# A change to a kernel

A Trainium2 kernel in raw Bass. Each change is traced through the code before it is run; then its result is given, and at the end why.

## The inputs

From the reference program:

~~~python
D_MODEL = 1024
BATCH = 1
SEQ = 1024
DEPTH = 1
DEC_BATCH = 8
DEC_SEQ = 4
PAST_LEN = 8192
PAGE_SIZE = 128
PLE_DIM = 256
GDN_WIDTH = D_MODEL // 2
GDN_HEAD_DIM = 128
GDN_HEADS = GDN_WIDTH // GDN_HEAD_DIM
GDN_QKV_DIM = 3 * GDN_WIDTH
GDN_CONV = 4
GDN_CHUNK = 64
SC_WIDTH = D_MODEL - GDN_WIDTH
SC_CONV = 3
D_FF = 4 * D_MODEL
EPS = 1e-6
OFF_QKV = 0
OFF_A = OFF_QKV + GDN_QKV_DIM
OFF_B = OFF_A + GDN_HEADS
OFF_Z = OFF_B + GDN_HEADS
OFF_SC_B = OFF_Z + GDN_WIDTH
OFF_SC_C = OFF_SC_B + SC_WIDTH
OFF_SC_H = OFF_SC_C + SC_WIDTH
IN_DIM = OFF_SC_H + SC_WIDTH
kernel_name = "hymba_gdn_shortconv_decode_step"
_drawn_inputs = setup_inputs
def setup_inputs(seed: int = 0) -> dict:
    key = jax.random.key(seed)
    ks = jax.random.split(key, 24)
    f32 = jnp.float32
    nrm = lambda k_, shape, scale: jax.random.normal(k_, shape, f32) * scale
    gain = lambda k_, shape: 1.0 + 0.02 * jax.random.normal(k_, shape, f32)
    a_init = jax.random.uniform(ks[10], (DEPTH, GDN_HEADS), f32, 1.0, 16.0)
    dt = jnp.exp(jax.random.uniform(ks[11], (DEPTH, GDN_HEADS), f32, np.log(1e-3), np.log(1e-1)))
    return {
        "x_prompt": nrm(ks[0], (BATCH, SEQ, D_MODEL), 1.0),
        "x_sample": nrm(ks[1], (DEC_BATCH, DEC_SEQ, D_MODEL), 1.0),
        "state_gdn_conv": nrm(ks[2], (DEPTH, DEC_BATCH, GDN_CONV - 1, GDN_QKV_DIM), 1.0),
        "state_gdn": nrm(ks[3], (DEPTH, DEC_BATCH, GDN_HEADS, GDN_HEAD_DIM, GDN_HEAD_DIM), 0.3),
        "state_sc_conv": nrm(ks[4], (DEPTH, DEC_BATCH, SC_CONV - 1, SC_WIDTH), 1.0),
        "p_prompt": nrm(ks[5], (DEPTH, BATCH, SEQ, PLE_DIM), 1.0),
        "p_sample": nrm(ks[6], (DEPTH, DEC_BATCH, DEC_SEQ, PLE_DIM), 1.0),
        "norm_mix": gain(ks[7], (DEPTH, D_MODEL)),
        "w_in": nrm(ks[8], (DEPTH, D_MODEL, IN_DIM), D_MODEL ** -0.5),
        "w_conv_qkv": nrm(ks[9], (DEPTH, GDN_CONV, GDN_QKV_DIM), GDN_CONV ** -0.5),
        "a_log": jnp.log(a_init),
        "dt_bias": dt + jnp.log(-jnp.expm1(-dt)),
        "w_gdn_norm": gain(ks[12], (DEPTH, GDN_HEAD_DIM)),
        "w_conv_sc": nrm(ks[13], (DEPTH, SC_CONV, SC_WIDTH), SC_CONV ** -0.5),
        "w_out": nrm(ks[14], (DEPTH, D_MODEL, D_MODEL), D_MODEL ** -0.5),
        "norm_mlp": gain(ks[15], (DEPTH, D_MODEL)),
        "w_up": nrm(ks[16], (DEPTH, D_MODEL, D_FF), D_MODEL ** -0.5),
        "w_down": nrm(ks[17], (DEPTH, D_FF, D_MODEL), D_FF ** -0.5),
        "norm_ple": gain(ks[18], (DEPTH, D_MODEL)),
        "w_ple_gate": nrm(ks[19], (DEPTH, D_MODEL, D_MODEL), D_MODEL ** -0.5),
        "w_ple_proj": nrm(ks[20], (DEPTH, PLE_DIM, D_MODEL), PLE_DIM ** -0.5),
        "norm_f": gain(ks[21], (D_MODEL,)),
    }
def setup_inputs(seed=0):
    import zlib
    import numpy as np
    out = dict(_drawn_inputs(seed))
    spreads = {}
    factors = {'w_gdn_norm': 8.0, 'norm_mlp': 3.749, 'norm_ple': 8.0, 'norm_f': 2.747}
    for name, (base, spread) in spreads.items():
        noise = np.random.default_rng([zlib.crc32(name.encode()), seed]).standard_normal(out[name].shape)
        drawn = base * np.exp(spread * noise) if base else spread * noise
        out[name] = jnp.asarray(drawn.astype(out[name].dtype))
    for name, factor in factors.items():
        out[name] = (out[name] * factor).astype(out[name].dtype)
    return out
~~~

## The kernel

This version passes the check below. Parts that the changes do not touch are left out, as marked.

~~~python
import concourse.bass as bass
from concourse import mybir
from contextlib import ExitStack
P = 128
D = 1024
KD = D // P
TP = 1024
NB = 8
NT = 4
TS = NB * NT
T = TP + TS
TH = T // 3
# ... lines 13 to 16 left out
NQ = QKV // P
SCW = D - GW
NSC = SCW // P
CW = 4
SW = 3
PAD = CW - 1
SEG = PAD + NT
PRE = PAD + TP + NB * SEG
# ... lines 25 to 41 left out
U_QKV, U_V, U_Z, U_SC, U_OUT = 1, 1 + 2 * H, 1 + NQ, 1 + NQ + NSC, 1 + NQ + 4 * NSC
# ... lines 43 to 81 left out
class Signals:
    def __init__(self, sem):
# ... lines 84 to 101 left out
        self.mm_done = sem("mm_done")
        self.evacuated = sem("evacuated")
# ... lines 104 to 107 left out
        self.chain = sem("chain")
# ... lines 109 to 111 left out
        self.state_put = sem("state_put")
        self.conv_step = sem("conv_step")
        self.silu_made = sem("silu_made")
        self.state_saved = sem("state_saved")
# ... lines 116 to 178 left out
        self.ab_mm = sem("ab_mm")
        self.ab_kept = sem("ab_kept")
# ... lines 181 to 205 left out
        self.r_chain = sem("r_chain")
# ... lines 207 to 212 left out
def trunk(nc, x_p, x_s, st_qkv, st_gdn, st_sc, p_p, p_s, norm_mix, w_in, w_cq, a_log, dt_bias, w_gn, w_cs,
# ... lines 214 to 217 left out
    MUL, ADD, SUB, MAX, MIN = ALU.mult, ALU.add, ALU.subtract, ALU.max, ALU.min
# ... lines 219 to 229 left out
    with ctx:
        def sb(name, shape, dt=f32, scope=ctx):
            return scope.enter_context(nc.sbuf_tensor(name, shape, dt))
        def sem(name):
            return ctx.enter_context(nc.semaphore(name))
        act_hi = sb("act_hi", [P, KD, T], f32r)
        act_lo = sb("act_lo", [P, KD, T], f32r)
# ... lines 237 to 241 left out
        r_b = sb("r_b", [P, T])
# ... lines 243 to 257 left out
        qkv = sb("qkv", [P, NQ, T], scope=mixer)
# ... lines 259 to 265 left out
        pre = [sb(f"pre{i}", [P, PRE], scope=mixer) for i in range(2)]
# ... lines 267 to 280 left out
        st_O = sb("st_O", [P, NQ, PAD * (NB + 1)], scope=mixer)
# ... lines 282 to 298 left out
        st_T = sb("st_T", [P, NQ, PAD * NB], scope=first)
# ... lines 300 to 315 left out
        S = sb("S", [P, H, P], scope=mixer)
# ... lines 317 to 319 left out
        u_hi = [sb(f"u_hi{i}", [P, FC, T], f32r, scope=tail) for i in range(2)]
        u_lo = [sb(f"u_lo{i}", [P, FC, T], f32r, scope=tail) for i in range(2)]
        xres = sb("xres", [P, KD, T], scope=tail)
        ssq = sb("ssq", [P, T], scope=tail)
        tm = [sb(f"tm{i}", [P, TH], scope=tail) for i in range(2)]
        sq = [sb(f"sq{i}", [P, TH], scope=tail) for i in range(2)]
        tail.close()
        late = ExitStack()
        qkv_room = sb("qkv_room", [P, NQ, T], scope=late)
        x_col = [sb(f"x_col{i}", [P, T], scope=late) for i in range(2)]
        late.close()
        ple = ExitStack()
        p_hi = sb("p_hi", [P, KP, T], f32r, scope=ple)
        p_lo = sb("p_lo", [P, KP, T], f32r, scope=ple)
        p_tok = [sb(f"p_tok{t}", [P, PLE], scope=ple) for t in range(NTT + 1)]
        gate = sb("gate", [P, H, T], scope=ple)
        y_tok = [sb(f"y_tok{i}", [P, D], scope=ple) for i in range(3)]
        ple.close()
        pg = [ctx.enter_context(nc.psum_tensor(f"pg{i}", [P, 512], f32)) for i in range(3)]
# ... lines 339 to 347 left out
        sm = Signals(sem)
# ... lines 349 to 352 left out
        def cols(n):
            return slice(n * TH, (n + 1) * TH)
# ... lines 355 to 360 left out
        def samples(ap):
            return ap[:, PAD + TP:PRE].rearrange("p (b s) -> p b s", s=SEG)
        def sample_cv(ap):
            return samples(ap)[:, :, 0:NT]
# ... lines 365 to 379 left out
                MLP_ORDER.append(("up", _c + 1))
            MLP_ORDER.append(("down", _c))
        LAST_TILES = (range(0, 2), range(2, 5), range(5, NTT + 1))
        def last_product(hf, g):
            return (g // 3, g % 3) if hf == 0 else (g % 4, g // 4)
        WIDE = 2 * P
# ... lines 386 to 392 stand in the diff
        A, R = bk[0:3], bk[3:5]
        def chunk(c):
            return slice(c * P, (c + 1) * P)
        def unit_kind(b):
            if b < U_Z:
                return "kqv"[(b - U_QKV) // H], (b - U_QKV) % H
# ... lines 399 to 438 left out
        def sample_heads(a):
            return qkv[:, a * H:(a + 1) * H, TP:T]
        def by_head():
            return pre[1][:, PAD:PAD + TP].rearrange("p (h i m) -> p h i m", h=H, m=TS)
        def placed():
            pitch = pre[1][:, :].ap[0][0]
            return bass.AP(pre[1], PAD, [[pitch, P], [TS * NB, H], [TS + NT, NB], [1, NT]])
        def by_token(ap):
            return ap.rearrange("p (h b t) -> p h b t", h=H, t=NT)
# ... lines 448 to 455 left out
        def _(sp):
# ... lines 457 to 461 left out
            def load_in(b):
                if b < U_OUT:
                    load_w(b, 0, win_v[:, :, offset(b):offset(b) + P], KD)
                else:
                    x = b - U_OUT
                    load_w(b, 0, wout_v[:, :, x * P:(x + 1) * P], KD)
            for t in range(NTT + 1):
                src = x_p[0, t * P:(t + 1) * P, :] if t < NTT else x_s.rearrange("b t d -> (b t) d")
                sp.dma_start(x_tok[t][0:tokens(t), :], src).then_inc(x_loaded[t], 16)
                if t == 0:
                    sp.dma_start(n_mix[:, :], norm_mix[0].rearrange("(k p) -> p k", p=P),
# ... lines 473 to 481 stand in the diff
            load(dtb[:, :], dt_bias.to_broadcast([P, H]))
            for w in range(CW):
                load(cq_w[:, :, w], w_cq[0, w].rearrange("(j p) -> p j", p=P))
            load_in(U_QKV + 1)
            for w in range(SW):
                load(cs_w[:, :, w], w_cs[0, w].rearrange("(j p) -> p j", p=P))
# ... lines 488 to 491 left out
            for b in range(U_QKV + 2, U_F + 2):
                load_in(b)
# ... lines 494 to 496 left out
            def load_xcol(x, j):
                for b in range(4):
                    f = slice(j * P + 32 * b, j * P + 32 * b + 32)
                    dst = x_col[x][32 * b:32 * b + 32, :]
                    sp.dma_start(dst[:, 0:TP].rearrange("i (q j) -> i q j", j=32),
                                 x_p[0, :, f].rearrange("(q i) j -> i q j", i=32)).then_inc(xcol_in[x], 16)
                    sp.dma_start(dst[:, TP:T], x_s.rearrange("b t d -> (b t) d")[:, f]).then_inc(xcol_in[x], 16)
            def load_y(half, part, count):
                sp.wait_ge(sm.y_spilled, 16 * (NSC - 1))
                sp.wait_ge(sm.r_vec, 4 * (count - 1))
                for i in range(NSC - 1):
                    sp.dma_start(qkv[:, 2 * H + i, part], y_dram[i * P:(i + 1) * P, part]).then_inc(yt_loaded[half], 16)
            for k, c, l, a, e in PLAN:
                if k == "begin":
# ... lines 511 to 515 left out
                    load_in(U_F + 2)
                elif k == "y" and c == 1 and l == 4:
                    sp.wait_ge(sm.chain, CHAIN_G)
                    sp.wait_ge(sm.state_put, NQ)
# ... lines 520 to 522 left out
                elif k == "s_kk" or k == "s_xt" or k == "s_y":
# ... lines 524 to 527 left out
                    sp.dma_start(oc_p[0, 0, :, f], flat(buf)[0:PAD, :]).then_inc(sm.states_out, 16)
                    sp.dma_start(oc_s[0, :, :, f].rearrange("b w f -> (b w) f"),
                                 flat(buf)[PAD:PAD * (NB + 1), :]).then_inc(sm.states_out, 16)
                elif k == "vturn" and c == 0:
# ... lines 532 to 541 left out
                    sp.dma_start(qkv[:, H:2 * H, TP:T], z_dram[:, :, TP:T].rearrange("h p t -> p h t")) \
# ... lines 543 to 554 left out
                if k == "kturn":
# ... lines 556 to 558 left out
                    sp.dma_start(qkv[:, H:2 * H, chunk(c)], z_dram[:, :, chunk(c)].rearrange("h p t -> p h t")) \
                        .then_inc(zc_in[c % 2], 16)
                if k == "vturn" and c == NTT - 2:
                    load_y(0, slice(0, TP - 2 * P), NTT - 2)
                if k == "sum" and c == NTT - 1:
                    load_y(1, slice(TP - 2 * P, T), NTT)
# ... lines 565 to 568 left out
                for b, n in thirds(a, e):
                    if n == 2 and b + 3 < U_OUT + 2:
                        load_in(b + 3)
# ... lines 572 to 590 left out
            for hf in range(2):
# ... lines 592 to 596 left out
                if hf == 0:
                    sp.wait_ge(sm.mm_done, 12 * U_PLE)
# ... lines 599 to 609 left out
        def _(pe):
            mm, turn = nc.tensor.matmul, nc.tensor.transpose
            def products(bank, terms):
                for i, (w, a) in enumerate(terms):
                    last = mm(pg[bank][:, 0:TH], w, a, start=i == 0, stop=i == len(terms) - 1)
                return last
            def group(b, p, q, s, bank, terms):
                if 12 * b + q - 2 * s > 0:
                    pe.wait_ge(sm.evacuated, twelfths(b, p, q - 2 * s))
                products(bank, terms).then_inc(sm.mm_done, s)
            def panel_ready(b, p):
                pe.wait_ge(sm.w_lo_made, at(b + 1, p, 2))
            def parts(slot, kt, d, hi, lo, n):
                wh = w_hi[slot][:, :, :].rearrange("p (k d) m -> p k d m", k=kt)
                wl = w_lo[slot][:, :, :].rearrange("p (k d) m -> p k d m", k=kt)
                out = []
                for k in range(kt):
                    out += [(wh[:, k, d, :], hi[:, k, cols(n)]), (wh[:, k, d, :], lo[:, k, cols(n)]),
# ... lines 628 to 638 stand in the diff
                for d in range(per):
                    for n in range(3):
                        if ready is not None and d == 0:
                            pe.wait_ge(*ready(n))
                        if banks_out is not None and d == 0:
                            pe.wait_ge(sm.evacuated, banks_out[n])
                        s = 4 // per
                        group(b, p, (3 * d + n) * s, s, n, parts(b % 2, kt, d, hi, lo, n))
# ... lines 647 to 649 left out
            for t in range(NTT + 1):
# ... lines 651 to 655 left out
                        pe.wait_ge(sm.xw_made, i - 3)
                    for k in range(4):
                        f = slice((4 * hf + k) * P, (4 * hf + k + 1) * P)
                        last = turn(bk[i % 4][:, k * P:k * P + n], x_tok[t][0:n, f], ident[0:n, 0:n])
                    last.then_inc(sm.x_turned, 1)
                if t in (4, 7):
# ... lines 662 to 669 stand in the diff
            for j in range(NSC):
# ... lines 671 to 682 stand in the diff
            mm(bk[1][:, :], ones[:, :], AT[1][:, :, :], start=True, stop=True)
            mm(bk[2][:, 0:TS], ones[0:TS, :], X[0][0:TS, 0, 0:TS], start=True, stop=True).then_inc(sm.r_chain, 1)
            pe.wait_ge(sm.ab_kept, 3)
            for t in range(NTT + 1):
                last = turn(bk[3][0:tokens(t), t * AB:(t + 1) * AB], qkv[0:AB, 0, t * P:t * P + tokens(t)],
                            ident[0:AB, 0:AB])
            last.then_inc(sm.ab_turned, 1)
            first_group(2)
# ... lines 691 to 694 left out
            for b in range(U_QKV + 1, U_F):
                unit(b, 0, KD, act_hi, act_lo, then=row_turn if b == U_F - 2 else None)
                if b == U_F - 3:
                    pe.wait_ge(sm.chain, CHAIN_LOG_A)
                    pe.wait_ge(sm.masks_made, MASKS)
                    pe.wait_ge(sm.r_chain, 9)
# ... lines 701 to 704 left out
            def fill(a, e):
                for i in range(a, e):
# ... lines 707 to 709 left out
                    if r == 0:
                        if n == 0:
                            panel_ready(b, 0)
                        pe.wait_ge(sm.evacuated, 12 * b + 4 * n - 8)
                    k, r = divmod(r, 3)
                    w = (w_hi, w_hi, w_lo)[r][b % 2][:, k, :]
                    last = mm(pg[n][:, 0:TH], w, (act_hi, act_lo, act_hi)[r][:, k, cols(n)],
                              start=k == 0 and r == 0, stop=k == KD - 1 and r == 2)
                    if k == KD - 1 and r == 2:
                        last.then_inc(sm.mm_done, 4)
# ... lines 720 to 723 left out
            def old_state(c):
# ... lines 725 to 729 left out
                per_head(lambda h, v: mm(obank(c)[:, v], S[:, h, :], qkv[:, h, chunk(c)], start=h == 0, stop=False)) \
# ... lines 731 to 739 left out
            for k, c, l, a, e in PLAN:
                x = c % 2
                s = c // 2 % 2
                if k == "kk":
# ... lines 744 to 751 left out
                    per_head(lambda h, v: mm(A[x][:, v], qkv[:, H + h, chunk(c)], qkv[:, H + h, chunk(c)],
                                             start=True, stop=True)).then_inc(sm.kk_mm, 1)
                elif k == "kq":
# ... lines 755 to 757 left out
                    per_head(lambda h, v: mm(A[2][:, v], qkv[:, H + h, chunk(c)], qkv[:, h, chunk(c)],
# ... lines 759 to 803 left out
                elif k == "vturn":
# ... lines 805 to 809 left out
                    per_head(lambda h, v: turn(A[x][:, v], qkv[:, 2 * H + h, chunk(c)], ident[:, :])) \
                        .then_inc(sm.vt_mm, 1)
                elif k == "into" and c > 0:
                    pe.wait_ge(sm.s_updated, 4 * c)
                    per_head(lambda h, v: mm(R[1][:, v], qkv[:, H + h, chunk(c)], S[:, h, :], start=True, stop=True)) \
# ... lines 815 to 923 left out
            def out_unit(x, i):
                b = U_OUT + x
                panel_ready(b, i)
                for n in range(3):
                    group(b, i, 4 * n, 4, n, parts(b % 2, KD, 0, act_hi, act_lo, n))
            panel_ready(U_OUT, 0)
# ... lines 930 to 932 left out
            for n in range(3):
                pe.wait_ge(sm.evacuated, 12 * U_OUT + 4 * n - 8)
                for i, k in enumerate(MIX_ORDER):
                    pe.wait_ge(sm.mix_lo_d, KD * n + i + 1)
                    terms = ((w_hi, act_hi), (w_hi, act_lo), (w_lo, act_hi))
                    for r, (w, m) in enumerate(terms):
                        last = mm(pg[n][:, 0:TH], w[U_OUT % 2][:, k, :], m[:, k, cols(n)],
                                  start=i == r == 0, stop=i == KD - 1 and r == 2)
                last.then_inc(sm.mm_done, 4)
# ... lines 942 to 945 left out
            def sum_squares():
                for n in range(3):
                    last = mm(bk[n][:, 0:TH], ones[:, :], ssq[:, cols(n)], start=True, stop=True)
                last.then_inc(sm.rms_mm, 1)
            def mlp_sums():
                pe.wait_ge(sm.ssq_added, 2 + 3 * KD)
                pe.wait_ge(sm.evacuated, 12 * U_MLP)
# ... lines 953 to 967 left out
            for kind, c in MLP_ORDER:
                u = up_unit(c) if kind == "up" else down_unit(c)
                if kind == "up" and c == 0:
                    for i in range(FC // 2):
                        for x in range(2):
                            unit(u + x, i, KD, act_hi, act_lo, lambda n: (sm.split_lo, KD * (n + 1)),
                                 then=mlp_sums if i == x == 0 else None)
                elif kind == "up":
                    pe.wait_ge(sm.evacuated, 12 * u - 2)
                    with pe.Fori(0, FC // 2) as i:
                        for x in range(2):
                            unit(u + x, i, KD, act_hi, act_lo, lambda n: (sm.split_lo, KD * (n + 1)))
# ... lines 980 to 984 left out
            for hf in range(2):
                u = U_PLE + 5 * hf
                for i in range(2):
                    for x in range(2):
                        unit(u + x, i, KD, act_hi, act_lo, lambda n: (sm.split_lo, 3 * KD + KD * (n + 1)),
# ... lines 990 to 1012 left out
            panel_ready(b, 0)
            for g in range(12):
                d, n = last_product(1, g)
                group(b, 0, g, 1, g % 3, parts(b % 2, KP, d, p_hi, p_lo, n))
# ... lines 1017 to 1021 left out
        def _(act):
            def op(out, in_, func, **kw):
                return nc.scalar.activation(out, in_, func, **kw)
            def split_w(b, p):
                if isinstance(p, int) and b + 2 * p == 2:
                    act.wait_ge(sm.ab_mm, 3)
                elif b >= 2:
                    act.wait_ge(sm.mm_done, twelfths(b - 1, p, 0))
                act.wait_ge(raw_in[b % 2], at(16 * (b // 2 + 1), p, 16))
                act.wait_ge(sm.consts_made, 3)
                op(w_hi[b % 2][:, :, :], w_raw[b % 2][:, :, :], ACT.Copy).then_inc(sm.w_hi_made, 1)
            def unit_done(b, p):
                if b + 2 + (2 * p if isinstance(p, int) else 0) < N_UNITS:
                    split_w(b + 2, p)
# ... lines 1036 to 1042 left out
                    .then_inc(sm.x_squared, 1)
            act.wait_ge(sm.consts_made, 3)
            for t in range(NTT + 1):
                n = tokens(t)
                for hf in range(2):
                    i = 2 * t + hf
# ... lines 1049 to 1056 stand in the diff
                square(t)
            act.wait_ge(sm.x_squared, NTT + 1)
            op(r_tok[:, :], r_tok[:, :], ACT.Sqrt, scale=1.0 / D, bias=eps[:, 0:1]).then_inc(sm.r_chain, 1)
            act.wait_ge(sm.st_turned, 1)
            op(st_T[:, :, :], bk[4][:, 0:288].rearrange("p (j b) -> p j b", j=NQ), ACT.Copy).then_inc(sm.st_ready, 1)
            op(sc_T[:, :, :], bk[4][:, 288:352].rearrange("p (j b) -> p j b", j=NSC), ACT.Copy) \
                .then_inc(sm.st_ready, 1)
            split_w(2, 0)
            act.wait_ge(sm.r_chain, 6)
            op(r_b[:, 0:512], bk[0][:, :], ACT.Copy).then_inc(sm.r_chain, 1)
            op(r_b[:, 512:TP], bk[1][:, :], ACT.Copy).then_inc(sm.r_chain, 1)
            op(r_b[:, TP:T], bk[2][:, 0:TS], ACT.Copy).then_inc(sm.r_chain, 1)
            act.wait_ge(sm.ab_turned, 1)
            op(ab_tokens()[:, 0:NTT, :], bk[3][:, 0:NTT * AB].rearrange("p (t c) -> p t c", t=NTT), ACT.Copy) \
                .then_inc(sm.ab_copied, 1)
            op(ab_tokens()[0:TS, NTT, :], bk[3][0:TS, NTT * AB:NPAR * AB], ACT.Copy).then_inc(sm.ab_copied, 1)
            def silu_unit(b):
                act.wait_ge(sm.conv_step, 4 * b)
                j, y = feature(b), cv[(b - 1) % 2]
                op(qkv[:, j, 0:TP], y[:, 0:TP], ACT.Silu)
                op(qkv[:, j, TP:T].rearrange("p (b t) -> p b t", t=NT), sample_cv(y), ACT.Silu) \
# ... lines 1078 to 1080 left out
            for b in range(U_QKV, U_F):
                unit_done(b, 0)
                if b == U_QKV:
# ... lines 1084 to 1087 left out
                    act.wait_ge(sm.chain, CHAIN_ABS)
                    op(t_b[:, :, :], t_b[:, :, :], ACT.Exp, scale=-1.0).then_inc(sm.ab_exp, 1)
                silu_unit(b)
                if b == U_F - 3:
# ... lines 1092 to 1100 left out
                    act.wait_ge(sm.chain, CHAIN_G)
# ... lines 1102 to 1106 left out
            def before_sum(c):
# ... lines 1108 to 1111 left out
                op(comb[:, :, :], qkv[:, 0:H, chunk(c)], ACT.Square, scale=float(P) * EPS ** 0.5) \
# ... lines 1113 to 1117 left out
            def mixed(i, n):
                k = MIX_ORDER[i]
                if k < H:
# ... lines 1121 to 1123 left out
                    src = qkv[:, k, cols(n)]
                elif k < KD - 1:
# ... lines 1126 to 1128 left out
                    src = qkv[:, H + k, cols(n)]
                else:
                    act.wait_ge(sm.y_made, 3 * (NSC - 1) + n + 1)
                    src = cv[1][:, cols(n)]
                op(act_hi[:, k, cols(n)], src, ACT.Copy).then_inc(sm.mix_hi, 1)
            log_exp()
            for k, c, l, a, e in PLAN:
# ... lines 1136 to 1178 left out
                elif k == "vturn":
                    act.wait_ge(sm.vt_mm, c + 1)
                    act.wait_ge(sm.sk_step, 2 * c + 2)
                    for h in range(H):
                        op(qkv[:, 2 * H + h, chunk(c)], A[x][:, h * P:(h + 1) * P], ACT.Copy, scale=sqk[:, c, h:h + 1]) \
# ... lines 1184 to 1195 left out
                elif k == "sum":
                    act.wait_ge(sm.op_mm, c + 1)
                    op(qkv[:, 0:H, chunk(c)], heads(obank(c)), ACT.Copy).then_inc(sm.o_kept, 1)
# ... lines 1199 to 1208 left out
                elif k == "mix":
                    act.wait_ge(sm.mm_done, 12 * (U_OUT - 1) + 4 * c + 4)
# ... lines 1211 to 1252 left out
                for b, n in thirds(a, e):
# ... lines 1254 to 1259 left out
                    if name == "z" and n == 2:
                        act.wait_ge(sm.evacuated, 12 * b + 12)
                        op(cv[i % 2][:, 0:T], cv[i % 2][:, 0:T], ACT.Silu).then_inc(sm.z_silu, 1)
# ... lines 1263 to 1266 left out
            def rms(scale_count):
# ... lines 1268 to 1271 left out
                for n in range(3):
                    act.wait_ge(sm.rms_log, 3 * scale_count)
                    op(r_b[:, cols(n)], r_b[:, cols(n)], ACT.Exp, scale=-0.5).then_inc(sm.rms_ready, 1)
# ... lines 1275 to 1281 left out
            def out_pair(i):
                last = isinstance(i, int)
                for x in range(2):
# ... lines 1285 to 1287 left out
                    for n in range(3):
# ... lines 1289 to 1291 left out
                        act.wait_ge(sm.evacuated, twelfths(b, i, 4 * n + 4))
# ... lines 1293 to 1295 left out
                        op(sq[g % 2][:, :], x_flat[:, ds(i * 2 * T + x * T + n * TH, TH)], ACT.Square) \
# ... lines 1297 to 1304 left out
            for kind, c in MLP_ORDER:
                u = up_unit(c) if kind == "up" else down_unit(c)
                if kind == "up":
                    with act.Fori(0, FC // 2) as i:
                        for x in range(2):
                            for n in range(3):
                                g = 3 * x + n
                                base = ups + g + 1
                                act.wait_ge(sm.evacuated, twelfths(u + x, i, 4 * n + 4))
# ... lines 1314 to 1316 left out
                                if c >= 2 and n == 0:
                                    act.wait_ge(sm.mm_done, 12 * (down_unit(c - 2) + 4))
                                act.wait_ge(sm.consts_made, 3)
                                op(u_hi[c % 2][:, ds(2 * i + x, 1), cols(n)].rearrange("p a t -> p (a t)"),
# ... lines 1321 to 1327 left out
                else:
                    for i in range(2):
                        for x in range(2):
                            for g in range(6):
                                act.wait_ge(sm.evacuated, twelfths(u + x, i, 2 * g + 2))
                                act.wait_ge(sm.ssq_added, at(3 * KD + 6 * x + g + 1, i, 12))
                                op(sq[g % 2][:, :], xres[:, 4 * i + 2 * x + g // 3, cols(g % 3)], ACT.Square) \
# ... lines 1335 to 1355 left out
            def p_high():
# ... lines 1357 to 1361 left out
                for k in range(KP):
                    op(p_hi[:, k, TP:T], bk[4][:, k * TS:(k + 1) * TS], ACT.Copy).then_inc(sm.p_hi_made, 1)
            for hf in range(2):
                u = U_PLE + 5 * hf
                def gates(i):
                    for x in range(2):
                        for n in range(3):
                            act.wait_ge(sm.evacuated, twelfths(u + x, i, 4 * n + 4))
                            act.wait_ge(sm.consts_made, 3)
                            op(gate[:, ds(2 * i + x, 1), cols(n)].rearrange("p a t -> p (a t)"),
# ... lines 1372 to 1377 left out
                for g in range(12):
# ... lines 1379 to 1382 left out
                    op(sq[g % 2][:, :], xres[:, k, cols(n)], ACT.Square).then_inc(sm.sq_made, 1)
                    act.wait_ge(sm.sq_made, 6 * KD + 12 * hf + g + 1)
                    op(xres[:, k, cols(n)], xres[:, k, cols(n)], ACT.Copy, scale=n_fin[:, k:k + 1]) \
# ... lines 1386 to 1392 left out
        def _(dve):
            tt, ts_, stt = nc.vector.tensor_tensor, nc.vector.tensor_scalar, nc.vector.scalar_tensor_tensor
            def split_w(b, p):
                dve.wait_ge(sm.w_hi_made, at(b + 1, p, 2))
                if isinstance(p, int) and b + 2 * p == 0:
                    tt(w_hi[0][:, :, 2 * H:AB], w_raw[0][:, :, 0:2 * H], w_hi[0][:, :, 0:2 * H].bitcast(f32), SUB) \
                        .then_inc(sm.w_lo_made, 1)
                    return
                tt(w_lo[b % 2][:, :, :], w_raw[b % 2][:, :, :], w_hi[b % 2][:, :, :].bitcast(f32), SUB) \
                    .then_inc(sm.w_lo_made, 1)
            def unit_done(b, p):
                if b + 2 + (2 * p if isinstance(p, int) else 0) < N_UNITS:
                    split_w(b + 2, p)
            def product_ready(b, p, q):
                dve.wait_ge(sm.mm_done, twelfths(b, p, q))
            steps = [0]
            def link(ins):
                steps[0] += 1
                ins.then_inc(sm.chain, 1)
                dve.wait_ge(sm.chain, steps[0])
            def ab_rows(n):
# ... lines 1414 to 1420 stand in the diff
                for hf in range(2):
                    i = 2 * t + hf
                    dve.wait_ge(sm.x_turned, i + 1)
                    if i >= 4:
                        dve.wait_ge(sm.xlo_odd if hf else sm.xlo_even, t - 1)
                    tt(ring[i % 4][:, :, 0:n], heads(bk[i % 4])[:, :, 0:n], spread(n_mix[:, 4 * hf:4 * hf + 4], n), MUL) \
                        .then_inc(sm.xw_made, 1)
# ... lines 1428 to 1435 stand in the diff
            dve.wait_ge(sm.r_chain, 1)
            nc.vector.reciprocal(r_tok[:, :], r_tok[:, :]).then_inc(sm.r_chain, 1)
            dve.wait_ge(sm.r_chain, 2)
            for i in range(2):
                tt(AT[i][:, :, :], ident[:, None, :].to_broadcast([P, 4, P]), spread(r_tok[:, 4 * i:4 * i + 4], P),
                   MUL).then_inc(sm.r_chain, 1)
            ts_(X[0][0:TS, 0, 0:TS], ident[0:TS, 0:TS], r_tok[0:TS, NTT:NPAR], None, MUL).then_inc(sm.r_chain, 1)
            split_w(2, 0)
            def to_columns(buf, n):
                a = n * TH
                e = min(a + TH, TP)
                last = tt(buf[:, PAD + a:PAD + e], pg[n][:, 0:e - a], r_b[:, a:e], MUL)
                if n == 2:
# ... lines 1449 to 1459 stand in the diff
                    dve.wait_ge(sm.evacuated, 12 * b + 12)
                    if b > 2:
                        dve.wait_ge(sm.silu_made, b - 2)
                    ts_(cv[x][:, 0:CV], pre[x][:, 0:CV], cq_w[:, j, 0:1], None, MUL).then_inc(sm.conv_step, 1)
                else:
                    dve.wait_ge(sm.conv_step, 4 * (b - 1) + w)
                    stt(cv[x][:, 0:CV], pre[x][:, w:w + CV], cq_w[:, j, w:w + 1], cv[x][:, 0:CV], MUL, ADD) \
# ... lines 1467 to 1476 left out
            def rates():
                dve.wait_ge(sm.ab_copied, 2)
                dve.wait_ge(sm.buffers_zeroed, ZEROED)
                tt(par[:, 0:NTT, :], ab_tokens()[:, 0:NTT, 0:2 * H], ab_tokens()[:, 0:NTT, 2 * H:AB], ADD) \
                    .then_inc(sm.ab_added, 1)
                tt(par[0:TS, NTT, :], ab_tokens()[0:TS, NTT, 0:2 * H], ab_tokens()[0:TS, NTT, 2 * H:AB], ADD) \
# ... lines 1483 to 1486 left out
                link(tt(t_a[:, :, :], par[:, :, 0:H], dtb[:, None, :].to_broadcast([P, NPAR, H]), ADD))
                link(ts_(t_b[:, :, :], t_a[:, :, :], -1.0, None, MUL))
                link(tt(t_b[:, :, :], t_b[:, :, :], t_a[:, :, :], MAX))
                assert steps[0] == CHAIN_ABS
            def log1p_start():
                dve.wait_ge(sm.ab_exp, 3)
                link(ts_(t_c[:, :, :], t_b[:, :, :], 2.0, None, ADD))
                link(nc.vector.reciprocal(t_c[:, :, :], t_c[:, :, :]))
                link(tt(t_b[:, :, :], t_b[:, :, :], t_c[:, :, :], MUL))
                link(tt(t_c[:, :, :], t_b[:, :, :], t_b[:, :, :], MUL))
                link(ts_(log_a[:, :, :], t_c[:, :, :], 1.0 / 19, None, MUL))
            def log1p_terms(degrees):
                for d in degrees:
                    link(stt(log_a[:, :, :], log_a[:, :, :], 1.0 / d, t_c[:, :, :], ADD, MUL))
            def log1p_end():
                link(stt(log_a[:, :, :], log_a[:, :, :], 1.0, t_b[:, :, :], ADD, MUL))
                link(ts_(t_a[:, :, :], t_a[:, :, :], 0.0, None, MAX))
                link(stt(log_a[:, :, :], log_a[:, :, :], 2.0, t_a[:, :, :], MUL, ADD))
                link(stt(log_a[:, :, :], log_a[:, :, :], -1.0, alog[:, None, :].to_broadcast([P, NPAR, H]), MUL, MUL))
                assert steps[0] == CHAIN_LOG_A
                link(ts_(beta[:, :, :], beta[:, :, :], 1.0, None, ADD))
                link(nc.vector.reciprocal(beta[:, :, :], beta[:, :, :]))
                assert steps[0] == CHAIN_BETA
            def decays():
                dve.wait_ge(sm.g_copied, 2)
                dve.wait_ge(sm.g_exp, 2)
                link(tt(kf[:, :], bk[0][0:TS, 36:40], g_tok[0:TS, NTT, :], SUB))
# ... lines 1514 to 1524 stand in the diff
                convolve(b)
                if b == 1:
                    log1p_start()
                elif b == 2:
                    log1p_terms((17, 15, 13, 11))
# ... lines 1530 to 1548 left out
            def third(b, n):
                name, i = unit_kind(b)
                if b < U_Z:
                    qkv_third(b, n)
# ... lines 1553 to 1557 left out
                product_ready(b, 0, 4 * n + 4)
                if name == "h":
                    if n == 0:
                        dve.wait_ge(sm.sc_put, i + 1)
                    to_columns(pre[1], n).then_inc(sm.evacuated, 4)
                else:
# ... lines 1564 to 1574 left out
                    tt(y[:, cols(n)], pg[n][:, 0:TH], r_b[:, cols(n)], MUL).then_inc(sm.evacuated, 4)
                if n == 2:
                    unit_done(b, 0)
            def short_tap(i, w):
                src = pre[1][:, w + 1:w + 1 + CV]
# ... lines 1580 to 1604 left out
            def scaled(c):
                dve.wait_ge(sm.rs_step, 2 * (c + 1))
                dve.wait_ge(sm.o_kept, c + 1)
                o = qkv[:, 0:H, chunk(c)]
                stt(o, o, gnw[:, 0:1], rs[:, :, :], MUL, MUL).then_inc(sm.o_scaled, 1)
            for k, c, l, a, e in PLAN:
# ... lines 1611 to 1685 left out
                elif k == "into" and c > 0:
                    dve.wait_ge(sm.in_mm, c)
                    dve.wait_ge(sm.vs_made, 4 * (c + 1))
                    for h in range(H):
                        stt(rv[:, h, :], R[1][:, h * P:(h + 1) * P], eneg[:, c, h:h + 1],
                            qkv[:, 2 * H + h, chunk(c)], MUL, ADD).then_inc(sm.r_vec, 1)
# ... lines 1692 to 1708 left out
                elif k == "mix":
                    for i in range(KD):
# ... lines 1711 to 1715 left out
                        tt(act_lo[:, j, cols(c)], src, act_hi[:, j, cols(c)].bitcast(f32), SUB).then_inc(sm.mix_lo_d, 1)
                elif k == "scale":
                    scaled(c)
                if k == "update" and c == 1:
                    dve.wait_ge(sm.zs_loaded, 16)
                    o = qkv[:, 0:H, TP:T]
                    stt(o, o, gnw[:, 0:1], qkv[:, H:2 * H, TP:T], MUL, MUL).then_inc(sm.q_gated, 1)
# ... lines 1723 to 1765 left out
                elif k == "s_put":
# ... lines 1767 to 1769 left out
                    for h in range(H):
                        now = S_in[:, h, 4 * c:4 * c + 4, :]
                        tt(now, now, heads(PUT_BANKS[h]), ADD).then_inc(sm.s_out_made, 1)
# ... lines 1773 to 1780 left out
            def split_x(gain, n, count):
                for k in range(KD):
                    dve.wait_ge(sm.split_hi, count + KD * n + k + 1)
                    stt(act_lo[:, k, cols(n)], xres[:, k, cols(n)], gain[:, k:k + 1],
                        act_hi[:, k, cols(n)].bitcast(f32), MUL, SUB).then_inc(sm.split_lo, 1)
# ... lines 1786 to 1794 left out
            def out_pair(i):
                for x in range(2):
                    b = U_OUT + x
                    for n in range(3):
                        product_ready(b, i, 4 * n + 4)
                        if n == 0:
                            dve.wait_ge(sm.x_blocked, at(x + 1, i, 2))
                        x_t = rows(xres[:, ds(2 * i + x, 1), cols(n)])
                        tt(x_t, x_t, pg[n][:, 0:TH], ADD).then_inc(sm.evacuated, 4)
# ... lines 1804 to 1813 left out
            for kind, c in MLP_ORDER:
                u = up_unit(c) if kind == "up" else down_unit(c)
                if kind == "up":
                    with dve.Fori(0, FC // 2) as i:
                        for x in range(2):
                            for n in range(3):
# ... lines 1820 to 1822 left out
                                product_ready(u + x, i, 4 * n + 4)
                                dve.wait_ge(sm.usq_made, at(ups + g + 1, i, 6))
                                stt(tm[g % 2][:, :], pg[n][:, 0:TH], 0.0, r_b[:, cols(n)], MAX, MUL) \
                                    .then_inc(sm.evacuated, 4)
                                dve.wait_ge(sm.u_hi_made, at(ups + g + 1, i, 6))
                                k = ds(2 * i + x, 1)
                                tt(rows(u_lo[c % 2][:, k, cols(n)]), sq[g % 2][:, :],
                                   rows(u_hi[c % 2][:, k, cols(n)]).bitcast(f32), SUB).then_inc(sm.u_lo_made, 1)
                            unit_done(u + x, i)
                    ups += 3 * FC
                else:
                    def down_pair(i):
                        for x in range(2):
                            for g in range(6):
                                product_ready(u + x, i, 2 * g + 2)
                                x_t = rows(xres[:, ds(4 * i + 2 * x + g // 3, 1), cols(g % 3)])
                                tt(x_t, x_t, pg[g % 3][:, 0:TH], ADD).then_inc(sm.evacuated, 2)
# ... lines 1840 to 1861 left out
            def p_low():
# ... lines 1863 to 1867 left out
                for k in range(KP):
                    dve.wait_ge(sm.p_hi_made, 3 * KP)
                    tt(p_lo[:, k, TP:T], bk[4][:, k * TS:(k + 1) * TS], p_hi[:, k, TP:T].bitcast(f32), SUB) \
                        .then_inc(sm.p_lo_made, 1)
            for hf in range(2):
                u = U_PLE + 5 * hf
                def gates(i):
                    for x in range(2):
                        for n in range(3):
# ... lines 1877 to 1879 left out
                            product_ready(u + x, i, 4 * n + 4)
                            dve.wait_ge(sm.gate_made, at(12 * hf + g + 1, i, 6))
                            tt(tm[g % 2][:, :], pg[n][:, 0:TH], r_b[:, cols(n)], MUL).then_inc(sm.evacuated, 4)
# ... lines 1883 to 1888 left out
                for g in range(12):
                    d, n = last_product(hf, g)
                    product_ready(u + 4, 0, g + 1)
                    tt(tm[g % 2][:, :], pg[g % 3][:, 0:TH], gate[:, d, cols(n)], MUL).then_inc(sm.evacuated, 1)
                    dve.wait_ge(sm.evacuated, twelfths(u + 4, 0, g + 1))
                    x_t = xres[:, 4 * hf + d, cols(n)]
# ... lines 1895 to 1901 left out
        def _(pool):
# ... lines 1903 to 1912 left out
            for i, (s, v) in enumerate(free):
                nc.gpsimd.memset(token[:, i:i + 1], 0.0).then_inc(s, v)
            for t in range(NTT + 1):
# ... lines 1916 to 1918 left out
                tt(act_lo[:, 4:8, t * P:t * P + n], ring[i % 4][:, :, 0:n],
                   act_hi[:, 4:8, t * P:t * P + n].bitcast(f32), SUB).then_inc(sm.xlo_odd, 1)
            for buf in (par[:, :, :], g_tok[:, :, :], pre[0][:, 0:PAD], pre[1][:, 0:PAD]):
                nc.gpsimd.memset(buf, 0.0).then_inc(sm.buffers_zeroed, 1)
            nc.gpsimd.memset(eps_o[:, :], float(P) * EPS * EPS).then_inc(sm.buffers_zeroed, 1)
            def sequences(ap, n):
                return ap.rearrange("p (b w) -> p b w", w=n)
            def put_state(b):
                x, j = (b - 1) % 2, feature(b)
                if b > 2:
# ... lines 1929 to 1934 stand in the diff
                copy(sequences(st_O[:, j, PAD:PAD * (NB + 1)], PAD), samples(pre[x])[:, :, NT:SEG]) \
                    .then_inc(sm.state_saved, 1)
            pool.wait_ge(sm.buffers_zeroed, ZEROED)
            pool.wait_ge(sm.st_ready, 2)
            for b in (1, 2):
# ... lines 1940 to 1957 left out
            for m, n in ((m_smp, P // NT), (m_blk, NB)):
                v = m[:, :].rearrange("p (n r) -> p n r", r=NT)
                keep(v, 0, [[-NT, n], [0, NT]], 1)
                keep(v, NT - 1, [[NT, n], [0, NT]], -1)
            keep(m_row[:, :], 0, [[-NT, TS]], 1)
            keep(m_row[:, :], NT - 1, [[NT, TS]], -1)
# ... lines 1964 to 1970 left out
            for b in range(U_QKV, U_F):
# ... lines 1972 to 1978 left out
            def decayed(c):
                pool.wait_ge(sm.e_made, c)
                pool.wait_ge(sm.qsq_made, c + 1)
                q = qkv[:, 0:H, chunk(c)]
                tt(q, q, E[:, :, :], MUL).then_inc(sm.qg_made, 1)
            def third(b, n):
# ... lines 1985 to 1989 left out
                if name == "z":
                    if n == 2:
                        pool.wait_ge(sm.z_silu, i + 1)
                        pool.dma_start(z_dram[i], cv[i % 2][:, 0:T]).then_inc(z_spilled[i % 2], 16)
                if name == "c" and n == 0:
                    if i > 0:
                        pool.wait_ge(sm.sc_step, SW * i)
                    copy(samples(pre[1])[:, :, 1:PAD], sequences(sc_T[:, i, :], 2)).then_inc(sm.sc_put, 1)
                if name == "h":
                    pool.wait_ge(sm.evacuated, 12 * b + 4 * n + 4)
                    a = n * TH
                    e = min(a + TH, TP)
                    last = tt(pre[1][:, PAD + a:PAD + e], pre[1][:, PAD + a:PAD + e], cv[1][:, a:e], MUL)
                    if n == 2:
                        now = samples(pre[1])[:, :, PAD:SEG]
                        last.then_inc(sm.h_scaled, 1)
                        last = tt(now, now, cv[1][:, TP:T].rearrange("p (b t) -> p b t", t=NT), MUL)
                    last.then_inc(sm.ch_made, 1)
                    if n == 2:
                        pool.wait_ge(sm.ch_made, 3 * i + 3)
                        pool.wait_ge(sm.h_scaled, i + 1)
                        copy(sc_O[:, i, 0:2], pre[1][:, TP + 1:TP + PAD]).then_inc(sm.state_saved, 1)
                        copy(sequences(sc_O[:, i, 2:2 * (NB + 1)], 2), samples(pre[1])[:, :, NT + 1:SEG]) \
                            .then_inc(sm.state_saved, 1)
                if name == "b":
                    pool.wait_ge(sm.evacuated, 12 * b + 4 * n + 4)
                    pool.wait_ge(sm.sc_step, SW * i + SW)
                    a = n * TH
                    e = min(a + TH, TP)
                    last = tt(cv[1][:, a:e], cv[1][:, a:e], cv[0][:, a:e], MUL)
                    if n == 2:
                        now = cv[1][:, TP:T].rearrange("p (b t) -> p b t", t=NT)
                        last = tt(now, now, sample_cv(cv[0]), MUL)
                    last.then_inc(sm.y_made, 1)
                    if n == 2 and i < NSC - 1:
                        pool.wait_ge(sm.y_made, 3 * i + 3)
                        pool.dma_start(y_dram[i * P:(i + 1) * P, :], cv[1][:, 0:T]).then_inc(sm.y_spilled, 16)
            for k, c, l, a, e in PLAN:
# ... lines 2028 to 2047 left out
                elif k == "s_begin":
                    pool.wait_ge(sm.conv_step, 4 * NQ)
                    pool.wait_ge(sm.state_saved, 2 * NQ)
                    nc.gpsimd.memset(pre[1][:, PAD:PAD + TP], 0.0).then_inc(sm.q_pool, 1)
# ... lines 2052 to 2065 left out
                if k == "scale":
                    pool.wait_ge(sm.o_scaled, c + 1)
                    pool.wait_ge(zc_in[x], 16 * (c // 2 + 1))
                    o = qkv[:, 0:H, chunk(c)]
                    tt(o, o, qkv[:, H:2 * H, chunk(c)], MUL).then_inc(sm.gated, 1)
# ... lines 2071 to 2076 left out
            def add_squares(g, base, i=0, step=0, third=None):
                n = g % 3 if third is None else third
                pool.wait_ge(sm.sq_made, at(base + g + 1, i, step))
                tt(ssq[:, cols(n)], ssq[:, cols(n)], sq[g % 2][:, :], ADD).then_inc(sm.ssq_added, 1)
# ... lines 2081 to 2118 left out
~~~

## The check

Each version is built for the chip and then run in the instruction-level simulator with its race detector on. The run must end, and the outputs must be finite and agree with the reference within bounds. A version can fail by a data race, a semaphore race, a deadlock, NaN or inf, wrong values, a read of memory that it has not written, or a refusal by the build. The simulator fills memory that was never written with NaN and refuses most reads of bytes that still belong to an earlier tile.

## Change 1, to the kernel above

~~~diff
--- before.py
+++ after.py
@@ -386,7 +386,7 @@
         AB = 4 * H
         def ab_tokens():
             return flat(LY[0])[:, 0:NPAR * AB].rearrange("p (t c) -> p t c", t=NPAR)
-        CHAIN_ABS, CHAIN_LOG_A, CHAIN_BETA, CHAIN_G = 3, 20, 22, 24
+        CHAIN_ABS, CHAIN_LOG_A, CHAIN_BETA, CHAIN_G = 5, 22, 24, 26
         PARAMS = 16 * (6 + CW + SW)
         ZEROED = 5
         ring = (XT0[0], XT0[1], PT0[0], PT0[1])
@@ -473,9 +473,10 @@
                                  allow_slow_non_contiguous=True).then_inc(sm.gain_in, 16)
                 if t == 1:
                     load_w(0, 0, win_v[:, :, OFF_A:OFF_A + P], KD)
+                if t == 3:
+                    load_in(U_QKV)
             sp.dma_start(st_in[:, :], st_qkv[0].rearrange("b w f -> (b w) f")).then_inc(sm.states_in, 16)
             sp.dma_start(sc_in[:, :], st_sc[0].rearrange("b w f -> (b w) f")).then_inc(sm.states_in, 16)
-            load_in(U_QKV)
             def load(dst, src):
                 sp.dma_start(dst, src, allow_slow_non_contiguous=True).then_inc(sm.params_in, 16)
             load(alog[:, :], a_log.to_broadcast([P, H]))
@@ -628,11 +629,18 @@
                             (wl[:, k, d, :], hi[:, k, cols(n)])]
                 return out
             def ab_group(n):
+                if n > 0:
+                    pe.wait_ge(sm.ab_kept, n)
                 terms = [(w_hi[0][:, k, :], a[:, k, cols(n)]) for k in range(KD) for a in (act_hi, act_lo)]
-                products(n, terms).then_inc(sm.ab_mm, 1)
-            def first_group(n):
-                pe.wait_ge(sm.ab_kept, n + 1)
-                products(n, parts(1, KD, 0, act_hi, act_lo, n)).then_inc(sm.mm_done, 16 if n == 0 else 4)
+                products(2, terms).then_inc(sm.ab_mm, 1)
+            def first_group(n, a=0, e=3 * KD):
+                if n == 2:
+                    pe.wait_ge(sm.ab_kept, 3)
+                for i, (w, m) in enumerate(parts(1, KD, 0, act_hi, act_lo, n)):
+                    if a <= i < e:
+                        last = mm(pg[n][:, 0:TH], w, m, start=i == 0, stop=i == 3 * KD - 1)
+                if e == 3 * KD:
+                    last.then_inc(sm.mm_done, 16 if n == 0 else 4)
             def unit(b, p, kt, hi, lo, ready=None, banks_out=None, then=None):
                 panel_ready(b, p)
                 per = KD // kt
@@ -662,8 +670,14 @@
                     whole = 3 if t == 4 else 6
                     pe.wait_ge(sm.xlo_even, whole)
                     pe.wait_ge(sm.xlo_odd, whole)
+                if t == 4:
                     panel_ready(0, 0)
-                    ab_group((t - 4) // 3)
+                    ab_group(0)
+                elif t in (5, 6, 7):
+                    panel_ready(U_QKV, 0)
+                    first_group(0, (t - 5) * KD, (t - 4) * KD)
+                if t == 7:
+                    ab_group(1)
             pe.wait_ge(sm.states_in, 32)
             for j in range(NQ):
                 turn(bk[4][:, j * 24:(j + 1) * 24], st_in[:, j * P:(j + 1) * P], ident[0:24, 0:24])
@@ -671,12 +685,10 @@
                 last = turn(bk[4][:, 288 + j * 16:288 + (j + 1) * 16], sc_in[:, j * P:(j + 1) * P],
                             ident[0:16, 0:16])
             last.then_inc(sm.st_turned, 1)
-            panel_ready(U_QKV, 0)
-            first_group(0)
+            first_group(1)
             pe.wait_ge(sm.xlo_even, NTT + 1)
             pe.wait_ge(sm.xlo_odd, NTT + 1)
             ab_group(2)
-            first_group(1)
             pe.wait_ge(sm.r_chain, 5)
             pe.wait_ge(sm.xw_made, 2 * (NTT + 1))
             mm(bk[0][:, :], ones[:, :], AT[0][:, :, :], start=True, stop=True)
@@ -1049,8 +1061,8 @@
                     act.wait_ge(sm.xw_made, i + 1)
                     op(act_hi[:, 4 * hf:4 * hf + 4, t * P:t * P + n], ring[i % 4][:, :, 0:n], ACT.Copy) \
                         .then_inc(sm.xhi_made, 1)
-                if t in (1, 5):
-                    split_w((t - 1) // 4, 0)
+                if t in (1, 3):
+                    split_w((t - 1) // 2, 0)
                 if 2 <= t < 6:
                     square(t - 2)
             for t in range(4, NTT + 1):
@@ -1414,7 +1426,7 @@
                 dve.wait_ge(sm.ab_mm, n + 1)
                 if n == 0:
                     dve.wait_ge(sm.x_squared, 2)
-                nc.vector.tensor_copy(qkv[0:AB, 0, cols(n)], pg[n][0:AB, 0:TH]).then_inc(sm.ab_kept, 1)
+                nc.vector.tensor_copy(qkv[0:AB, 0, cols(n)], pg[2][0:AB, 0:TH]).then_inc(sm.ab_kept, 1)
             dve.wait_ge(sm.gain_in, 16)
             for t in range(NTT + 1):
                 n = tokens(t)
@@ -1428,8 +1440,8 @@
                 dve.wait_ge(sm.xhi_made, 2 * t + 1)
                 tt(act_lo[:, 0:4, t * P:t * P + n], ring[2 * t % 4][:, :, 0:n],
                    act_hi[:, 0:4, t * P:t * P + n].bitcast(f32), SUB).then_inc(sm.xlo_even, 1)
-                if t in (2, 6):
-                    split_w((t - 2) // 4, 0)
+                if t in (2, 4):
+                    split_w((t - 2) // 2, 0)
                 if t in (5, 8):
                     ab_rows((t - 5) // 3)
             ab_rows(2)
@@ -1449,11 +1461,26 @@
                     last = tt(samples(buf)[:, :, PAD:SEG], pg[n][:, e - a:TH].rearrange("p (b t) -> p b t", t=NT),
                               r_b[:, TP:T].rearrange("p (b t) -> p b t", t=NT), MUL)
                 return last
+            def first_third(n):
+                a, e = n * TH, min(n * TH + TH, TP)
+                product_ready(U_QKV, 0, 4 * n + 4)
+                last = nc.vector.tensor_copy(pre[0][:, PAD + a:PAD + e], pg[n][:, 0:e - a])
+                if n == 2:
+                    last = nc.vector.tensor_copy(samples(pre[0])[:, :, PAD:SEG],
+                                                 pg[n][:, e - a:TH].rearrange("p (b t) -> p b t", t=NT))
+                last.then_inc(sm.evacuated, 16 if n == 0 else 4)
+            def first_norm():
+                dve.wait_ge(sm.r_chain, 9)
+                dve.wait_ge(sm.evacuated, 12 * U_QKV + 12)
+                now = pre[0][:, PAD:PAD + TP]
+                link(tt(now, now, r_b[:, 0:TP], MUL))
+                now = samples(pre[0])[:, :, PAD:SEG]
+                link(tt(now, now, r_b[:, TP:T].rearrange("p (b t) -> p b t", t=NT), MUL))
             def qkv_third(b, n):
                 if n == 0:
                     dve.wait_ge(sm.state_put, b)
                 product_ready(b, 0, 4 * n + 4)
-                to_columns(pre[(b - 1) % 2], n).then_inc(sm.evacuated, 16 if b == U_QKV and n == 0 else 4)
+                to_columns(pre[(b - 1) % 2], n).then_inc(sm.evacuated, 4)
             def tap(b, w):
                 x, j = (b - 1) % 2, feature(b)
                 if w == 0:
@@ -1514,11 +1541,15 @@
                 link(tt(ktl[:, :, :], bk[0][:, 40:72].rearrange("p (t h) -> p t h", h=H), g_tok[:, 0:NTT, :], SUB))
                 assert steps[0] == CHAIN_G
                 ts_(eneg[:, :, :], eneg[:, :, :], -1.0, None, MUL).then_inc(sm.gl_made, 1)
-            dve.wait_ge(sm.r_chain, 9)
+            dve.wait_ge(sm.state_put, U_QKV)
+            for n in range(3):
+                first_third(n)
+            first_norm()
             dve.wait_ge(sm.params_in, PARAMS)
             for b in range(U_QKV, U_F):
-                for n in range(3):
-                    qkv_third(b, n)
+                if b > U_QKV:
+                    for n in range(3):
+                        qkv_third(b, n)
                 unit_done(b, 0)
                 if b == 1:
                     rates()
@@ -1929,6 +1960,8 @@
                     pool.wait_ge(sm.conv_step, 4 * (b - 2))
                 copy(samples(pre[x])[:, :, 0:PAD], sequences(st_T[:, j, :], PAD)).then_inc(sm.state_put, 1)
             def keep_state(b):
+                if b == U_QKV:
+                    pool.wait_ge(sm.chain, 2)
                 x, j = (b - 1) % 2, feature(b)
                 pool.wait_ge(sm.evacuated, 12 * b + 12)
                 copy(st_O[:, j, 0:PAD], pre[x][:, TP:TP + PAD]).then_inc(sm.state_saved, 1)
~~~

### Trace

1. Hunks in order.
 - `CHAIN_*` constants: each rises by 2.
 - SP: `load_in(U_QKV)` moves ahead of `x_tok[4]`, touching `w_raw[1]` and `raw_in[1]`.
 - PE helpers: `ab_group` uses bank `pg[2]` only and waits `ab_kept`; `first_group` takes a term range.
 - PE token loop: `ab_group(0)` at t=4, thirds of `first_group(0)` at t=5, 6, 7, `ab_group(1)` at t=7.
 - PE after the loop: `first_group(1)` goes before `ab_group(2)`.
 - ACT: `split_w(1)` at t=3. DVE: `split_w(1)` at t=4.
 - `ab_rows` reads `pg[2]`.
 - DVE: new `first_third` and `first_norm` on `pre[0]`; `qkv_third` loses its 16.
 - DVE main loop: unit 1 is handled before the loop.
 - Pool: `keep_state(1)` waits `chain` 2.

2. Chain constants. `first_norm` makes two `link` calls, before `rates`, so `steps[0]` is 2 on entry. `rates` has three visible links ending at `assert steps[0] == CHAIN_ABS`, so 5. The later constants keep their old distances: 17, 2, 2. The asserts 22, 24 and 26 hold. The other visible waits use the names, so they move along.

3. Weight timing. Could ACT stall at t=3? `split_w(1, 0)` has `b + 2 * p == 1`, so neither `mm_done` nor `ab_mm` is waited; only `raw_in[1]` >= 16 and `consts_made`. The load is issued on SP after `x_tok[3]`. The body of `load_w` is left out. On DVE, `split_w(1)` at t=4 waits `w_hi_made` >= 2, reached at ACT t=3. The increments come in order 1 then 2 on one engine, and `w_lo_made` likewise: t=2 gives 1, t=4 gives 2. `panel_ready(U_QKV, 0)` waits 2. That closes it.

4. Deadlock through PE t=5? PE issues the turns of t=5 first, then waits for `w_lo_made` 2. DVE t=4 needs `x_turned` 10, from PE t=4 turns, which precede `ab_group(0)`. DVE t=5 needs `x_turned` 12, issued before the `first_group` wait. DVE t=5 also runs `ab_rows(0)`, needing `ab_mm` 1 from PE t=4 and `x_squared` 2, from ACT t=3. PE t=4 itself needs `xlo_even`/`xlo_odd` 3, supplied by t=2 work, and `w_lo_made` 1 from DVE t=2. PE t=7 then waits `ab_kept` 1, given by DVE t=5, which needs nothing from PE t=7. DVE t=8 waits `ab_mm` 2 and `x_turned` 18; PE t=8 turns wait `xw_made` up to 14. No cycle.

5. Are the moving operands ready? `first_group(0)` reads columns 0 to 351, tokens of t=0..2, covered by the wait for 3 at t=4. `ab_group(1)` and `first_group(1)` read 352 to 703, tiles 2..5, covered by 6 waited at t=7. `ab_group(2)` and `first_group(2)` read up to 1055 and follow the waits for `NTT + 1`. All closed.

6. Split accumulation in `pg[0]`. The trips are `0..8`, `8..16`, `16..24`; start falls on term 0 at t=5 and stop on term 23 at t=7. Between them PE turns write `bk` banks. The PSUM page says a start clears the bits of its own 2 KiB bank only. The three `pg` banks and the five visible `bk` indices make eight, so no turn clears `pg[0]`. The increment is attached only when `e == 3 * KD`, so 16 comes once, and `last` is bound because term 23 lies in that range. `mm_done` then goes 16, 20, 24.

7. `pg[2]` reuse. `ab_group(0)` → DVE copy, `ab_kept` 1 → `ab_group(1)` waits 1 → `ab_kept` 2 → `ab_group(2)` waits 2 → `ab_kept` 3 → `first_group(2)` waits 3. Every write after a read is ordered, and every read waits `ab_mm` n+1. `first_group(0)` and `first_group(1)` dropped their waits for `ab_kept`, but no ab product now lands in `pg[0]` or `pg[1]`, so there is nothing to protect. DVE reading `pg[2]` beside PE writing `pg[0]` uses different banks, which do not collide.

8. Weight overwrite. `split_w(2)` on ACT rewrites `w_hi[0]` after `ab_mm` >= 3; the third ab product is still last on that slot. `split_w(3)` on ACT rewrites `w_hi[1]` after `mm_done` >= 24, after `first_group(2)`. On DVE, `split_w(3)` follows `w_hi_made` 4. Ordered.

9. Late ring: PE waits `r_chain` 5 after `ab_group(2)`. DVE reaches those increments after `ab_rows(2)`, needing `ab_mm` 3, already issued. ACT's Sqrt needs `x_squared`, and its `split_w(2)` needs `ab_mm` 3. `r_chain` 9 needs PE's two-stage products, then ACT copies. DVE waits it only in `first_norm`, after `first_third(2)`, which needs `mm_done` 24; PE issues that after `ab_kept` 3. The `state_put` wait needs `st_ready` from ACT after `st_turned`; none of the printed lines on that path waits on later DVE work.

10. `first_third` by numbers: n=0 columns 0:352, wait 16, increment 16; n=1 352:704, wait 20, increment 4; n=2 704:1024 plus `pg[2][:, 320:352]` as 8 by 4, wait 24, increment 4. Total 24. PE unit 2 waits evacuated 16, 20, 24 for the three banks, each the value its own bank's copy gives. The copies have one PSUM input and an SBUF fp32 output, legal on VectorE.

11. Read after write in `first_norm`. The VectorE page warns that a same-engine read needs a semaphore. The lines are `dve.wait_ge(sm.evacuated, 12 * U_QKV + 12)`, 24. Does it cover the first copy of n=2, which has no increment of its own? It is followed on the same engine by the sample copy that increments; the VectorE page gives strict FIFO, and says an intervening DVE op removes the staleness. The norm also starts only after that later op's completion. `r_b` is guarded by `r_chain` 9, ACT's last copy; the two earlier increments take it from 6 through 8, so 9 needs all.

12. In-place products: input and output coincide exactly, both SBUF from partition 0. Each is waited through `chain`. The first covers `PAD:PAD+TP`, the second `samples[:, :, PAD:SEG]`; every column is scaled once, and the history columns, placed by `put_state`, are left alone as `to_columns` left them. Copy then multiply gives the same fp32 product. `tap` for b=1 reads after the second `link` wait.

13. Other readers of `pre[0]`: `keep_state(1)` would have seen raw values after evacuated 24, but `pool.wait_ge(sm.chain, 2)` covers both products. `put_state(3)` waits `conv_step` 4, which follows the norm. `pre[0]` pads were zeroed by Pool before `buffers_zeroed`, and `state_put` follows that. The loop skips `qkv_third` for b=1, and `unit_done(1, 0)` still runs.

14. Weighing: no fault was found. The riskiest new access is Pool's read of `pre[0]` in `keep_state(1)` against the in-place norm, closed by the `chain` 2 wait. Next is the triple use of `pg[2]`, closed by `ab_kept`. The left-out lines, chiefly `load_w` and any literal `chain` wait, are the remaining risk. The forecast is a pass.

Verdict before the run: it passes the check (chance of passing: 86 in 100).

### Result

The version passed the check. It also gave the right result on a Trainium2 chip.

## Why change 1 passed

A near version failed with a data race:

~~~text
RaceCondition: Single-core race (core 0)
READ(pre0) without proper synchronization with prior op WRITE(pre0) which is DVE instruction #42, but this READ is only synchronized with DVE instructions through #41.
Prior Instruction I-11408 : DVE TensorTensor wait:S[evacuated]>=24 out=[dt.float32@pre0_set+3:[[1083, 128], [1, 1024]]] in=[dt.float32@pre0_set+3:[[1083, 128], [1, 1024]], dt.float32@r_b_set:[[1056, 128], [1, 1024]]] op=AluOpType.mult  update:S[chain]++1
Current Instruction I-15147 :  PL TensorCopy wait:S[evacuated]>=24 out=[dt.float32@st_O_set+108:[[324, 128], [1, 3]]] in=[dt.float32@pre0_set+1024:[[1083, 128], [1, 3]]]  update:S[state_saved]++1
~~~

From that version to this one:

~~~diff
--- before.py
+++ after.py
@@ -1961,4 +1961,6 @@
                 copy(samples(pre[x])[:, :, 0:PAD], sequences(st_T[:, j, :], PAD)).then_inc(sm.state_put, 1)
             def keep_state(b):
+                if b == U_QKV:
+                    pool.wait_ge(sm.chain, 2)
                 x, j = (b - 1) % 2, feature(b)
                 pool.wait_ge(sm.evacuated, 12 * b + 12)
~~~

The risky spot is the saved convolution state of the first unit. In the earlier code `to_columns` multiplied by `r_b` while evacuating, so `evacuated` at 24 meant that `pre[0]` was final. Now `first_third` only copies raw products and raises `evacuated` to 24; `first_norm` scales `pre[0]` in place afterwards and signals through `chain`. Pool's `pool.wait_ge(sm.evacuated, 12 * b + 12)` is 24 for the first unit, so alone it admits a read before or during the scaling.

The added `pool.wait_ge(sm.chain, 2)` closes this. Only `link` visibly raises `chain`, and its first two calls are the prompt and the sample products.

The near version lacks exactly those lines. Its message names the pair: I-11408, DVE #42, writes `pre0` columns 3 to 1026 and updates `chain`; I-15147, the Pool copy to `st_O`, reads columns 1024 to 1026 after `evacuated` >= 24 only, which orders it through #41. The second copy, of the sample columns, would likely race with the second product in the same way; the message does not name it.

The deciding rule comes from the code and the message: a reader on another engine must wait on a count that is reached only after the last write. The architecture page agrees that engines synchronize only through semaphores. What values the near version would give on a chip is not run.

The trace in hindsight. The forecast was right. Step 13 decided it: it saw that `evacuated` 24 now precedes the norm and that `chain` 2 covers both products, which is the very pair in the near version's message. Step 11 has one false statement: "the VectorE page gives strict FIFO"; the PSUM and TensorE pages state that, while the VectorE page gives the intervening-op result. The recounted numbers stand: 5, 22, 24, 26; `mm_done` and `evacuated` 16, 20, 24; terms 0 to 23. Step 9's "two-stage products" is wrong: the printed PE lines make three products, into `bk[0]` to `bk[2]`, and the last raises `r_chain` to 6. Step 3 rested on the left-out body of `load_w`, and step 6 inferred the eight banks without the definition of `bk`. The pass removes the doubts of step 14 about `load_w` and literal `chain` waits for this program.

To carry over. When a scaling step moves from the evacuating instruction to a later in-place pass, find each reader on another engine that waits on the evacuation count and check that it also waits for the new last writer.
